# A change to a kernel

A Trainium2 kernel in raw Bass. Each change is traced through the code before it is run; then its result is given, and at the end why.

## The inputs

From the reference program:

~~~python
D_MODEL = 1024
BATCH = 1
SEQ = 512
DEPTH = 2
D_MIX = 1024
M_HEADS = 4
M_HEAD_DIM = 96
M_WIDTH = M_HEADS * M_HEAD_DIM
M_CHUNK = 128
CONV_WIDTH = 4
A_HEADS = 6
A_NOPE = 64
A_ROPE = 32
A_QK_DIM = A_NOPE + A_ROPE
A_V_DIM = 64
A_WIDTH = A_HEADS * A_V_DIM
A_Q_RANK = 256
A_KV_RANK = 128
ROPE_THETA = 10000.0
Q_BLOCK = 128
C_GROUPS = 4
C_GROUP_DIM = 64
C_WIDTH = C_GROUPS * C_GROUP_DIM
C_CHUNK = 128
IN_SIZES = (M_WIDTH, M_WIDTH, M_WIDTH, M_WIDTH, M_HEADS, M_HEADS,
            A_Q_RANK, A_KV_RANK, A_ROPE, C_WIDTH, C_WIDTH)
D_IN = 4 * M_WIDTH + 2 * M_HEADS + A_Q_RANK + A_KV_RANK + A_ROPE + 2 * C_WIDTH
N_GROUPS = 4
EXPERTS_PER_GROUP = 8
N_EXPERTS = N_GROUPS * EXPERTS_PER_GROUP
TOP_K = 2
D_EXPERT = 256
MOE_BLOCK = 256
EPS = 1e-6
N_MEM = 256
HEAD_DIM = 64
ROT_DIM = HEAD_DIM // 4
ROPE_THETA_2 = 500000.0
NEG_INF = -1e30
N_MIXERS = 3
A_HEADS_2 = D_MODEL // HEAD_DIM
A_WIDTH_2 = A_HEADS_2 * HEAD_DIM
A_PATTERNS = ((128, 1), (512, 4), (2048, 16))
def setup_inputs(seed=0):
    out = dict(first_inputs(seed))
    for name, value in second_inputs(seed + 1).items():
        if name != "x":
            out[name + "_2"] = value
    return out
def setup_inputs(seed=0):
    import zlib
    import numpy as np
    out = dict(_drawn_inputs(seed))
    spreads = {}
    factors = {'m_conv_b': 3.65,
     'a_q_norm': 4.406,
     'a_kv_norm': 2.764,
     'a_q_head_norm': 5.742,
     'a_k_head_norm': 4.276,
     'c_v_norm': 8.0,
     'c_b_s': 2.912,
     'ffn_norm': 3.095,
     'b_group': 8.0,
     'b_expert': 5.574,
     'b_lam_q1_2': 64.0,
     'b_lam_k1_2': 64.0,
     'b_lam_q2_2': 200.0,
     'b_lam_k2_2': 8.0,
     'mem_pre_g_2': 3.049,
     'ffn_post_g_2': 3.163,
     'b_sub_g_2': 19.262}
    for name, (base, spread) in spreads.items():
        noise = np.random.default_rng([zlib.crc32(name.encode()), seed]).standard_normal(out[name].shape)
        drawn = base * np.exp(spread * noise) if base else spread * noise
        out[name] = jnp.asarray(drawn.astype(out[name].dtype))
    for name, factor in factors.items():
        out[name] = (out[name] * factor).astype(out[name].dtype)
    return out
~~~

## The kernel

This version passes the check below. Parts that the changes do not touch are left out, as marked.

~~~python
import concourse.bass as bass
from concourse import mybir
from contextlib import ExitStack
P = 128
D = 1024
S = 512
TT = S // P
KC = D // P
LAYERS = 2
BANK = 512
EPS = 1e-6
M_HEADS, M_DIM = 4, 96
# ... lines 13 to 20 left out
C_GROUPS, C_DIM = 4, 64
# ... lines 22 to 26 left out
N_EXP = N_GROUPS * PER_GROUP
D_EXP = 256
HALF = P // 2
PAIRS = N_EXP // 2
SPILL = 2 * S // (HALF + 1)
# ... lines 32 to 37 left out
FF = 2816
FC = FF // P
# ... lines 40 to 46 left out
CONSTS, CONST_W = layout([
# ... lines 48 to 50 left out
CONST_MAIN = CONSTS["dilated"][0]
# ... lines 52 to 60 left out
def program(nc, a):
# ... lines 62 to 64 left out
    V, A, G, T = nc.vector, nc.scalar, nc.gpsimd, nc.tensor
    ctx = ExitStack()
    with ctx:
        def sb(name, width, dt=f32):
            return ctx.enter_context(nc.sbuf_tensor(name, [P, width], dt))
        def sem(name):
            return ctx.enter_context(nc.semaphore(name))
        x_all = sb("x_res", TT * D)
        RING = 4096
        ring = sb("ring_feat", 2 * RING + KC * S)
# ... lines 75 to 77 left out
        big = sb("big", 12288)
# ... lines 79 to 83 left out
        rows = sb("rows", 3 * S)
        route_i = sb("route_i", 2 * N_BLK + SPILL + 1, i32)
        ps = ctx.enter_context(nc.psum_tensor("ps", [P, 8, BANK], f32))
        x = x_all[:, :].rearrange("p (t d) -> p t d", t=TT)
        featv = feat.rearrange("p (c s) -> p c s", c=KC)
# ... lines 89 to 97 left out
        def view(buf, at, *shape):
            n = 1
            for s in shape:
                n *= s
            v = buf[:, at:at + n]
            if len(shape) == 1:
                return v
            names = "abcd"[:len(shape)]
            left = " ".join(names)
            return v.rearrange(f"p ({left}) -> p {left}", **{k: s for k, s in zip(names, shape)})
# ... lines 108 to 127 left out
        w_loaded = [sem("w_slot0_loaded"), sem("w_slot1_loaded")]
        bank_full = sem("bank_full")
        bank_read_dve, bank_read_act = sem("bank_read_dve"), sem("bank_read_act")
        normed_out = sem("normed_out")
        up_loaded = [[sem(f"up{s}_half{h}_loaded") for h in range(2)] for s in range(2)]
# ... lines 133 to 136 left out
        rows_turned, rowsT_ready, up_full, silu_ready = sem("rows_turned"), sem("rowsT_ready"), sem("up_full"), sem("silu_ready")
        hidden_ready, hidden_turned, hiddenT_ready = sem("hidden_ready"), sem("hidden_turned"), sem("hiddenT_ready")
        down_full, y_copied = sem("down_full"), sem("y_copied")
        spill = [{k: sem(f"spill{l}_{k}") for k in ("w", "rows", "turned", "rowsT", "up", "silu", "hidden", "hturned", "hiddenT",
# ... lines 141 to 150 left out
        count = {}
        def take(engine, what, n=1):
            at = count.get((engine, what), 0)
            count[(engine, what)] = at + n
            return at
        def bcast(ap, shape):
            return ap.to_broadcast(shape)
        reads_of, freed_by, slot_free, y_squares = {}, {}, [], []
        total = {"act": 0, "dve": 0}
        where, ring_state, handle, mix_start = {}, {"base": 0, "banks": list(range(8))}, {}, []
        def open_bank(pe, reader=None, until=None):
            q = take("pe", "bank")
            banks = ring_state["banks"]
            before = q - len(banks)
            if before >= ring_state["base"]:
                for s, n in freed_by[before]:
                    pe.wait_ge(s, n)
            frees = [] if until is None else [until]
            for e, s in (("act", bank_read_act), ("dve", bank_read_dve)):
                if reader in (e, "both"):
                    total[e] += 1
                    frees.append((s, total[e]))
            freed_by[q] = frees
            reads_of[q] = dict(total)
            where[q] = banks[(q - ring_state["base"]) % len(banks)]
            return ps[:, where[q], :]
        def bank_of(q):
            return ps[:, where[q], :]
        def set_ring(pe, banks):
            reads_settled("pe", pe)
            ring_state["base"], ring_state["banks"] = count.get(("pe", "bank"), 0), list(banks)
# ... lines 182 to 192 left out
        def pe_bank(pe, job, reader=None):
# ... lines 194 to 202 left out
        def read_bank(name, eng, read, reader=None):
# ... lines 204 to 231 left out
        def ring_slot(n, kc, width):
            return view(ring, (n % 2) * RING, kc, width)
# ... lines 234 to 253 left out
        def scale_x(act, j, t, buf):
            act.wait_ge(n_root, j + 1)
            A.activation(buf[:, t, :], x[:, t, :], ACT.Copy, scale=x_ss(j)).then_inc(n_scaled, 1)
        def turn_x(name, eng, t):
            j0, buf, gain = late[name]
            j = j0 - count.get((name, "raw"), 0) + t
            if name == "pe":
                eng.wait_ge(n_scaled, j0 + t + 1)
                banks = [open_bank(eng, until=(n_feat, j + 1)) for b in range(2)]
# ... lines 263 to 274 left out
        def feat_ready(pe, t):
            pe.wait_ge(n_feat, late["pe"][0] - count.get(("pe", "raw"), 0) + t + 1)
        def entry_norm(name, eng, buf, gain, added=None):
# ... lines 278 to 298 left out
        wk = cst[:, CONST_MAIN:CONST_W]
# ... lines 300 to 323 left out
        def product(bank, lhs, rhs, n):
            for k in range(n):
                yield T.matmul(bank, lhs(k), rhs(k), start=k == 0, stop=k == n - 1)
# ... lines 327 to 452 left out
        def conv_silu(name, eng, l):
            if name == "act":
                eng.wait_ge(conv_done, (l + 1) * QK_TILES)
                A.activation(conv[M], conv[M], ACT.Silu).then_inc(silu_done, 1)
        def up_tile(name, eng, l, t):
# ... lines 458 to 500 left out
            if name == "act":
                eng.wait_ge(bank_full, f + 1)
                A.activation(v_lat[:, t, :], bank, ACT.Copy).then_inc(bank_read_act, 1)
            if name == "pool":
# ... lines 505 to 509 left out
                G.tensor_tensor(out=ss, in0=ss, in1=bcast(stat[:, 255:256], [P, 12]), op=ALU.pow).then_inc(head_root, 1)
# ... lines 511 to 558 left out
        def a_turn(name, eng, l, u):
            width = (u % TT + 1) * P
            reader = "act" if u % 2 else "dve"
# ... lines 562 to 568 left out
            if name == reader:
# ... lines 570 to 572 left out
                if name == "act":
                    A.activation(dst, src, ACT.Copy).then_inc(bank_read_act, 1)
                else:
                    V.tensor_copy(dst, src).then_inc(bank_read_dve, 1)
        def a_output(name, eng, l, u):
# ... lines 578 to 580 left out
            if name == "pe":
                reader = "act" if u % 2 else "dve"
                eng.wait_ge(bank_read_act if u % 2 else bank_read_dve, reads_of[at["probT", u]][reader])
# ... lines 584 to 674 left out
        def tok_tile(name, eng, l, kind, t, w):
            width = 2 * C_WIDTH if kind == "uv" else M_WIDTH
            reader = "act" if t % 2 else "dve"
# ... lines 678 to 682 left out
            if name == reader:
# ... lines 684 to 688 left out
                if name == "act":
                    A.activation(dst, src, ACT.Copy).then_inc(bank_read_act, 1)
# ... lines 691 to 717 left out
        def gating_mix(name, eng, l):
# ... lines 719 to 721 left out
            for g in range(C_GROUPS):
                q, f = next_bank(name, "dve")
                cols = slice(g * C_DIM, (g + 1) * C_DIM)
# ... lines 725 to 733 left out
        def norm_sums(name, eng, l, src, n, w, sq, ss, ready):
# ... lines 735 to 741 left out
            if name == "pool":
# ... lines 743 to 745 left out
                G.tensor_tensor(out=ss, in0=ss, in1=stat[:, 255:256].unsqueeze(2).to_broadcast([P, TT, n]), op=ALU.pow).then_inc(out_root, 1)
# ... lines 747 to 754 left out
        def out_turn(name, eng, l, src, c, chunk, k):
            reader = "act" if chunk % 2 else "dve"
# ... lines 757 to 761 left out
            if name == reader:
                eng.wait_ge(bank_full, f + 1)
                copier(name, featv[:, chunk, :], S, p1(l, "out_g")[:, chunk:chunk + 1])(bank_of(q)).then_inc(
                    bank_read_act if name == "act" else bank_read_dve, 1)
        def mixing(name, eng, l):
            def slot(width):
                n = take(name, "ring")
                if name == "pe":
                    eng.wait_ge(w_loaded[n % 2], 16 * (n // 2 + 1))
# ... lines 771 to 903 left out
        def gate_outputs(name, eng, l):
            if name == "dve":
                eng.drain()
                eng.wait_ge(sigmoid_done, l + 1)
                for h in range(M_HEADS):
                    cols = slice(h * M_DIM, (h + 1) * M_DIM)
                    m = V.tensor_tensor(o_gate[:, :, cols], o_gate[:, :, cols], m_raw(h), ALU.mult)
                m.then_inc(m_gated, 1)
        def first_out(name, eng, l, m_norm):
            def slot():
                n = take(name, "ring")
                if name == "pe":
                    eng.wait_ge(w_loaded[n % 2], 16 * (n // 2 + 1))
                return ring_slot(n, KC, 512)
            def products(bank, t, w, chunks):
                for k in chunks:
                    m = T.matmul(bank, featv[:, k, t * P:(t + 1) * P], w[:, k, :], start=k == 6, stop=k == 2)
                return m
# ... lines 922 to 926 left out
            if name == "pe":
                y_squares.extend([0] * TT)
                banks = [open_bank(eng, until=(half_added, l * TT + t + 1)) for t in range(TT)]
                for k in early:
                    reader = "act" if k % 2 else "dve"
                    eng.wait_ge(bank_read_act if k % 2 else bank_read_dve, reads_of[at["outT", k]][reader])
# ... lines 933 to 943 left out
            for t in range(TT):
                f = take(name, "full")
                if name == "pe":
                    products(banks[t], t, w, tail).then_inc(bank_full, 1)
# ... lines 948 to 958 left out
            for t in range(TT):
# ... lines 960 to 968 left out
                if name == "pe":
                    products(halves[t], t, w, order[5:8]).then_inc(bank_full, 1)
# ... lines 971 to 991 left out
        R_A, R_B, R_C = 6 * D + 256, 2 * D, 5 * D
# ... lines 993 to 1002 left out
        low, high = view(tmp, R_B + 584, 2 * TT), view(tmp, R_B + 592, 2 * TT)
        in_block = view(tmp, R_B + 600, 2 * TT, N_BLK)
        g_exp, e_exp = view(tmp, R_B + 848, TT, N_GROUPS), view(tmp, R_B + 864, TT, N_EXP)
        shares, s_group, s_pair, gate = view(tmp, R_B + 992, 2 * TT), view(tmp, R_B + 1000, TT), view(tmp, R_B + 1004, TT), view(tmp, R_B + 1008, TT)
# ... lines 1007 to 1010 left out
        def turn_raw(name, eng, y0, t):
            for b, reader in enumerate(("act", "dve")):
# ... lines 1013 to 1018 left out
                if name == reader:
                    eng.wait_ge(bank_full, f + 1)
                    dst, src = featv[:, 4 * b:4 * b + 4, t * P:(t + 1) * P], bank_of(q).rearrange("p (k s) -> p k s", k=4)
                    if name == "act":
                        A.activation(dst, src, ACT.Copy).then_inc(bank_read_act, 1)
# ... lines 1024 to 1031 left out
        def route_tile(name, eng, l, j0, t):
# ... lines 1033 to 1048 left out
            if name == "act":
                eng.wait_ge(bank_read_dve, reads_of[q]["dve"])
                A.activation(raw[:, t, :], bank, ACT.Copy, scale=x_ss(j0 + t)).then_inc(bank_read_act, 1)
# ... lines 1052 to 1065 left out
        def mem_scale(act, l):
            act.wait_ge(mem_root, l + 1)
            for t in range(MT):
                A.activation(mem[:, t, :], mem[:, t, :], ACT.Copy, scale=mem_ss[:, t:t + 1]).then_inc(mem_scaled, 1)
# ... lines 1070 to 1090 left out
        def key_job(name, eng, l, c, i, w):
# ... lines 1092 to 1096 left out
            if name == "act":
                eng.wait_ge(bank_full, f + 1)
                A.activation(kv_stage(l, c)[:, i * N_MEM:(i + 1) * N_MEM], bank, ACT.Copy).then_inc(bank_read_act, 1)
        def value_job(name, eng, l, c, t, w, part=None):
            first, last = (0, KC) if part is None else (part * KC // 2, (part + 1) * KC // 2)
# ... lines 1102 to 1122 left out
        def first_keys(name, eng, l, jobs):
            n = count[(name, "ring")] - 1
            w = ring_slot(n, KC, 512)
            for i in jobs:
                if name == "pe" and i == 0:
                    eng.wait_ge(w_loaded[n % 2], 16 * (n // 2 + 1))
# ... lines 1129 to 1218 left out
        def mark(dve):
# ... lines 1220 to 1225 left out
            for j in range(2 * TT):
                V.tensor_scalar(hot_slot(j), c_("slots"), low[:, j:j + 1], None, ALU.is_equal).then_inc(slots_hot, 1)
# ... lines 1228 to 1334 left out
        def expert_loads(sp, l):
            for p in range(2, PAIRS):
                for h, freed in enumerate((up_half, up_full)):
                    sp.wait_ge(freed, l * PAIRS + p - 1)
                    load_up(sp, l, p, h)
                sp.wait_ge(down_full, l * PAIRS + p - 1)
# ... lines 1341 to 1344 left out
        def experts(name, eng, l):
# ... lines 1346 to 1362 left out
            def copy_rows(p):
                eng.wait_ge(rows_turned, g0 + p + 1)
                if p >= 2:
                    eng.wait_ge(up_full, g0 + p - 1)
# ... lines 1367 to 1371 left out
            def up(p):
                s, u = p % 2, 2 + p % 2
                eng.wait_ge(rowsT_ready, g0 + p + 1)
                if p >= 2:
                    eng.wait_ge(hidden_ready, g0 + p - 1)
# ... lines 1377 to 1383 left out
                m.then_inc(up_full, 1)
            def silu(p):
                eng.wait_ge(up_full, g0 + p + 1)
                if p >= 1:
                    eng.wait_ge(hidden_ready, g0 + p)
                A.activation(e_sg, ps[:, 2 + p % 2, 0:D_EXP], ACT.Silu).then_inc(silu_ready, 1)
            def multiply(p):
                eng.wait_ge(silu_ready, g0 + p + 1)
                if p >= 1:
                    eng.wait_ge(hidden_turned, g0 + p)
                V.tensor_tensor(e_h, e_sg, ps[:, 2 + p % 2, D_EXP:2 * D_EXP], ALU.mult).then_inc(hidden_ready, 1)
            def turn_hidden(p):
                eng.wait_ge(hidden_ready, g0 + p + 1)
# ... lines 1397 to 1418 left out
            def copy_y(p):
# ... lines 1420 to 1423 left out
                A.activation(e_y[s], ps[:, 6:8, :].rearrange("p b n -> p (b n)"), ACT.Copy).then_inc(y_copied, 1)
# ... lines 1425 to 1471 left out
        def spill_turn(name, eng, l, b):
# ... lines 1473 to 1480 left out
            if name == "pool":
                eng.indirect_dma_start(out=e_x[0], out_offset=None, in_=a["normed"],
                                       in_offset=bass.IndirectOffsetOnAxis(ap=slots_tok[:, PAIRS + b:PAIRS + b + 1], axis=0),
                                       bounds_check=S - 1, oob_is_err=False).then_inc(f["rows"], 16)
# ... lines 1485 to 1489 left out
            if name == "pe":
                eng.wait_ge(f["rows"], 16 * (b + 1))
# ... lines 1492 to 1498 left out
                m.then_inc(f["up"], 1)
                eng.wait_ge(f["hidden"], b + 1)
# ... lines 1501 to 1510 left out
            if name == "dve":
# ... lines 1512 to 1518 left out
                V.tensor_tensor(e_h, e_sg, ps[:, 2, D_EXP:2 * D_EXP], ALU.mult).then_inc(f["hidden"], 1)
                eng.wait_ge(f["hturned"], b + 1)
                V.tensor_copy(e_hT, ps[:, 4, 0:2 * P].rearrange("p (k s) -> p k s", k=2)).then_inc(f["hiddenT"], 1)
            if name == "act":
                eng.wait_ge(f["up"], b + 1)
                A.activation(e_sg, ps[:, 2, 0:D_EXP], ACT.Silu).then_inc(f["silu"], 1)
                eng.wait_ge(f["down"], b + 1)
                A.activation(e_y[0], ps[:, 6:8, :].rearrange("p b n -> p (b n)"), ACT.Copy).then_inc(f["copied"], 1)
        def pairs_complete(eng, l):
            for s in (rows_turned, rowsT_ready, up_full, hidden_ready, hidden_turned, hiddenT_ready, down_full, y_copied):
                eng.wait_ge(s, (l + 1) * PAIRS)
            for s in y_stored:
                eng.wait_ge(s, 16 * (l + 1) * PAIRS // 2)
        def spilled(name, eng, l):
            eng.wait_ge(spill_known, l + 1)
            used = eng.value_load(spill_used[0:1, 0:1], min_val=0, max_val=SPILL)
# ... lines 1535 to 1544 left out
            if name == "pool":
                for s in range(2):
                    eng.wait_ge(y_stored[s], 16 * (PAIRS // 2) * (l + 1))
                eng.nop().then_inc(rows_home, 1)
# ... lines 1549 to 1678 left out
        def dilated_act(act):
            def queries(c):
# ... lines 1681 to 1683 left out
                A.activation(l_qT[c % 2], ps[:, 7, :], ACT.Copy, scale=float(HD) ** -0.5).then_inc(l_qT_ready, 1)
# ... lines 1685 to 1690 left out
            def copy_probs(n):
# ... lines 1692 to 1694 left out
                A.activation(l_probT[n % 4][:, 0], ps[:, 4, :].rearrange("p (s q) -> p s q", s=TT), ACT.Copy).then_inc(l_probT_act, 1)
            def finish(c):
                act.wait_ge(l_out, (c + 1) * TT)
                A.activation(featv[:, c, :], ps[:, 6, :], ACT.Copy).then_inc(l_out_read, 1)
# ... lines 1699 to 1875 left out
        def differential_act(act, l):
            def queries(c):
# ... lines 1878 to 1880 left out
                A.activation(d_qT[c % 2], ps[:, 7, :], ACT.Copy, scale=float(HD) ** -0.5).then_inc(l_qT_ready, 1)
# ... lines 1882 to 1889 left out
            def copy_diff(n):
# ... lines 1891 to 1893 left out
                A.activation(d_probT[n % 3], ps[:, 4, :].rearrange("p (s q) -> p s q", s=TT), ACT.Copy).then_inc(d_probT_ready, 1)
# ... lines 1895 to 1903 left out
            def copy_out(c):
                act.wait_ge(d_out_turned, c + 1)
                A.activation(featv[:, c, :], ps[:, 7, :], ACT.Copy, scale=p2(l, "sub_g")).then_inc(d_outT, 1)
# ... lines 1907 to 1995 left out
        def mix_projection(name, eng, l):
            for c in range(6):
                n = take(name, "ring")
                w = ring_slot(n, KC, 512)
                if name == "pe":
                    eng.wait_ge(w_loaded[n % 2], 16 * (n // 2 + 1))
                for t in range(TT):
# ... lines 2003 to 2016 left out
                    if name == "dve" and c == 4:
                        if t == 0:
                            eng.wait_ge(bank_read_act, reads_of[count[("dve", "bank")] - 2]["act"])
# ... lines 2020 to 2033 left out
        def add_tile(name, eng, y, j, t, buf, nxt):
# ... lines 2035 to 2039 left out
            if name == "dve":
                eng.drain()
                eng.wait_ge(y_root, y + 1 - 2 * LAYERS * TT)
# ... lines 2043 to 2047 left out
        def read_y(name, eng, y, t, half, buf, post, q=None):
            cols = slice(half * 512, (half + 1) * 512)
# ... lines 2050 to 2056 left out
            if name == "dve":
                eng.wait_ge(bank_read_act, reads_of[q]["act"])
                V.tensor_tensor(buf[:, t, cols], bank, post[:, cols], ALU.mult).then_inc(bank_read_dve, 1)
        begun = {}
        def out_begin(pe):
            n = take("pe", "ring")
            set_ring(pe, range(8))
            pe.wait_ge(w_loaded[n % 2], 16 * (n // 2 + 1))
# ... lines 2065 to 2067 left out
        def out_products(pe, t, ks):
            for k in ks:
                assert k == begun["next"][t]
                m = T.matmul(begun["banks"][t], featv[:, k, t * P:(t + 1) * P], begun["w"][:, k, :], start=k == 0, stop=k == KC - 1)
                begun["next"][t] = k + 1
            return m
        def out_projection(name, eng, l, post, nxt, attended=False):
            buf = view(big, 0 if attended else 8192, TT, D)
# ... lines 2076 to 2081 left out
            for half in range(2):
                going = bool(begun) and half == 0
                if name != "pe" or not going:
                    n = take(name, "ring")
                    w = ring_slot(n, KC, 512)
                    if name == "pe":
                        eng.wait_ge(w_loaded[n % 2], 16 * (n // 2 + 1))
                for t in range(TT):
                    if name == "pe" and going:
                        out_products(eng, t, range(begun["next"][t], KC)).then_inc(bank_full, 1)
                        take(name, "full")
                    elif name == "pe":
                        def job(bank, t=t, w=w):
                            for k in range(KC):
                                yield T.matmul(bank, featv[:, k, t * P:(t + 1) * P], w[:, k, :], start=k == 0, stop=k == KC - 1)
# ... lines 2097 to 2099 left out
                    elif name != "pool":
# ... lines 2101 to 2108 left out
        def memory_queries(name, eng, l):
            first, second = slice(0, 2 * P), slice(2 * P, 4 * P)
            def products(bank, w, f, tokens):
                for k in range(KC):
                    m = T.matmul(bank[:, tokens], w[:, k, (f % 4) * P:(f % 4 + 1) * P], featv[:, k, tokens], start=k == 0, stop=k == KC - 1)
                return m
            for half in range(2):
                n = take(name, "ring")
                w = ring_slot(n, KC, 512)
                banks = {}
                if name == "pe":
                    eng.wait_ge(w_loaded[n % 2], 16 * (n // 2 + 1))
                    if half == 0:
                        feat_ready(eng, 1)
                for i in range(4):
                    f = 4 * half + i
                    reader = "act" if f % 2 else "dve"
                    if name == "pe":
                        banks[i] = count.get(("pe", "bank"), 0), open_bank(eng, reader)
                        if half == 0:
                            products(banks[i][1], w, f, first)
                        else:
                            products(banks[i][1], w, f, slice(0, S)).then_inc(bank_full, 1)
                            take(name, "full")
                    elif name != "pool":
                        banks[i] = take(name, "bank")
                    if half == 0 and i == 1:
                        turn_x(name, eng, TT - 1)
                if name == "pe" and half == 0:
                    feat_ready(eng, TT - 1)
                    for i in range(4):
                        products(banks[i][1], w, i, second).then_inc(bank_full, 1)
                        take(name, "full")
                elif name in ("act", "dve"):
                    for i in range(4):
                        f = 4 * half + i
                        full = take(name, "full")
                        if name == ("act" if f % 2 else "dve"):
                            eng.wait_ge(bank_full, full + 1)
                            copier(name, m_qT[:, f, :], S, float(X_DIM) ** -0.5)(bank_of(banks[i])).then_inc(
# ... lines 2149 to 2154 left out
        def memory_attention_pe(pe, l):
            u0, h0 = l * X_UNITS, l * X_HEADS
            def scores(n):
                h, t = divmod(n, TT)
# ... lines 2159 to 2206 left out
        def memory_attention_act(act, l):
# ... lines 2208 to 2214 left out
            def copy_probs(n):
                h, t = divmod(n, TT)
# ... lines 2217 to 2219 left out
                A.activation(x_probTs[h % 2][:, :, t * P:(t + 1) * P], ps[:, 2 + n % 2, 0:N_MEM]
                             .rearrange("p (s q) -> p s q", s=MT), ACT.Copy).then_inc(x_probT, 1)
            def finish(h):
                act.wait_ge(x_out, h0 + h + 1)
                A.activation(featv[:, 2 * h:2 * h + 2, :], ps[:, 4 + 2 * (h % 2):6 + 2 * (h % 2), :], ACT.Copy).then_inc(x_out_read, 1)
            for i in range(X_UNITS + 4):
                if i < X_UNITS:
                    expo(i)
                if 0 <= i - 2 < X_UNITS:
                    copy_probs(i - 2)
                if i >= 7 and i % TT == 3:
                    finish(i // TT - 1)
        def memory_attention(name, eng, l):
            if name == "pe":
                memory_attention_pe(eng, l)
            if name == "dve":
                memory_attention_dve(eng, l)
# ... lines 2237 to 2243 stand in the diff
                for kk in range(KC):
                    m = T.matmul(bank[:, tokens], w[:, kk, o:o + P], featv[:, kk, tokens], start=kk == 0, stop=kk == KC - 1)
                return m
            def silu(k, gq, f):
                if name == "act":
                    eng.wait_ge(bank_full, f + 1)
                    if k >= 2:
                        eng.wait_ge(bank_read_dve, reads_of[up_at[l, k - 2]]["dve"])
                    A.activation(ff_gate[k % 2], bank_of(gq), ACT.Silu).then_inc(bank_read_act, 1)
            def multiply(k, gq, uq, f):
                if name == "dve":
                    eng.wait_ge(bank_full, f + 1)
                    eng.wait_ge(bank_read_act, reads_of[gq]["act"])
                    V.tensor_tensor(hidden[:, k, :], ff_gate[k % 2], bank_of(uq), ALU.mult).then_inc(bank_read_dve, 1)
            for blk in range(FC // 2):
                n = take(name, "ring")
                w = ring_slot(n, KC, 512)
                if name == "pe":
                    eng.wait_ge(w_loaded[n % 2], 16 * (n // 2 + 1))
                if name == "pe" and blk == 0:
                    first, second, banks = slice(0, 2 * P), slice(2 * P, 4 * P), []
                    feat_ready(eng, 1)
                    for i in range(2):
                        for o, reader in ((i * P, "act"), (256 + i * P, "dve")):
                            banks.append((open_bank(eng, reader), o))
                            up_at[l, i] = count[("pe", "bank")] - 1
                            products(banks[-1][0], w, o, first)
                        if i == 0:
                            turn_x(name, eng, TT - 1)
                    feat_ready(eng, 3)
# ... lines 2274 to 2286 stand in the diff
                        at.append(take(name, "bank", 2))
                        if blk == 0 and i == 0:
                            turn_x(name, eng, TT - 1)
                    for i in range(2):
# ... lines 2291 to 2296 stand in the diff
            post, nxt = p2(l, "ffn_post"), None if l == LAYERS - 1 else p2(l + 1, "mix_g")
            y0 = take(name, "y", TT)
            j0 = 0 if nxt is None else take(name, "norm", TT)
            banks = {}
# ... lines 2301 to 2308 stand in the diff
            for k0, part in DOWN_PARTS:
                n = take(name, "ring")
                w = ring_slot(n, part, D)
# ... lines 2312 to 2318 stand in the diff
                                for half in range(2):
                                    m = product(k0 + j, j, t, half, w)
                        m.then_inc(bank_full, 1)
                if not final:
                    take(name, "full")
                    slot_done(name)
                    continue
                for t in range(TT):
                    for half in range(2):
                        if name == "pe":
                            for j in range(part):
                                m = product(k0 + j, j, t, half, w)
                            m.then_inc(bank_full, 1)
                            take(name, "full")
                        elif name != "pool":
                            read_y(name, eng, y0 + t, t, half, buf, post, first + 2 * t + half)
                    if name == "pe":
                        y_squares.append(reads_of[first + 2 * t + 1]["act"])
                    add_tile(name, eng, y0 + t, j0 + t, t, buf, nxt)
                    if nxt is not None:
# ... lines 2339 to 2385 left out
        def run(name, eng):
            handle[name] = eng
            if name == "pool":
                G.memset(stat[:, 255:256], -0.5)
                eng.drain()
                G.tensor_tensor(out=stat[:, 254:255], in0=stat[:, 255:256], in1=stat[:, 255:256], op=ALU.mult)
                eng.drain()
                G.tensor_tensor(out=stat[:, 254:255], in0=stat[:, 254:255], in1=stat[:, 255:256], op=ALU.pow)
# ... lines 2394 to 2396 left out
            for l in range(LAYERS):
                if name == "pe":
                    set_ring(eng, range(6))
                    mix_start.append((count.get(("pe", "bank"), 0), count.get(("pe", "full"), 0)))
                count[(name, "bank")], count[(name, "full")] = mix_start[l]
# ... lines 2402 to 2411 left out
                if name == "pe":
                    moe_ring.append(count[("pe", "ring")] - 1)
# ... lines 2414 to 2419 left out
                if name == "pe":
                    spilled(name, eng, l)
                    eng.wait_ge(y_copied, (l + 1) * PAIRS)
                    set_ring(eng, range(8))
# ... lines 2424 to 2430 left out
                eng.dma_start(cst[:, CONST_MAIN:], a["consts"][:, CONST_MAIN:]).then_inc(par2_loaded[1], 16)
                eng.dma_start(par[1][:, 0:PAR2_W], a["par2"][1]).then_inc(par2_loaded[1], 16)
            for l in range(LAYERS):
                mix_projection(name, eng, l)
                if l == 0:
                    dilated(name, eng, l)
                    qkv_free[0] = (l_out, UNITS)
                else:
                    differential(name, eng, l)
                    qkv_free[1] = (d_out_turned, KC)
                out_projection(name, eng, l, "mix_post", "mem_g", attended=True)
                memory_queries(name, eng, l)
                memory_attention(name, eng, l)
# ... lines 2444 to 2449 stand in the diff
        l_probT_act, l_probT_dve = sem("l_probT_act"), sem("l_probT_dve")
        l_out, l_out_read = sem("l_out"), sem("l_out_read")
        d_max, d_squared, d_sums, d_out_scaled = sem("d_max"), sem("d_squared"), sem("d_sums"), sem("d_out_scaled")
        d_out_turned, d_outT = sem("d_out_turned"), sem("d_outT")
        lam_sums, lam_exps, lam_ready = sem("lam_sums"), sem("lam_exps"), sem("lam_ready")
        d_weighed, d_mixed, d_turned, d_probT_ready = sem("d_weighed"), sem("d_mixed"), sem("d_turned"), sem("d_probT_ready")
        d_read = sem("d_read")
        block = ctx.enter_context(nc.Block())
        @block.tensor
        def _(pe):
            pe.wait_ge(ident_loaded, 16)
            run("pe", pe)
        @block.vector
# ... lines 2463 to 2474 left out
        def _(sp):
# ... lines 2476 to 2481 left out
            def load(src, kc, width):
# ... lines 2483 to 2485 left out
                sp.dma_start(ring_slot(n, kc, width), src).then_inc(w_loaded[n % 2], 16)
                n += 1
            def load_columns(src, widths, kc=KC, first=0):
                at = sum(widths[:first])
                for width in widths[first:]:
                    load(src[:, :, at:at + width], kc, width)
                    at += width
            for l in range(LAYERS):
# ... lines 2494 to 2519 left out
                sp.wait_ge(up_full, (l + 1) * PAIRS)
                if l + 1 < LAYERS:
# ... lines 2522 to 2526 left out
            for l in range(LAYERS):
                load_columns(a["w_mix_in"][l], [512] * 6, first=1 if l == 0 else 0)
# ... lines 2529 to 2532 left out
                load_columns(a["w_gate_up"][l], [512] * (FC // 2))
                for k0, part in DOWN_PARTS:
                    load(a["w_down"][l][:, k0:k0 + part, :], part, D)
            out_tiles = a["out"].rearrange("(t p) d -> p t d", p=P)
            for t in range(TT):
                sp.wait_ge(x_added, count[("dve", "y")] - TT + t + 1)
                sp.dma_start(out_tiles[:, t, :], x[:, t, :]).then_inc(out_stored, 16)
            sp.wait_ge(out_stored, 16 * TT)
def host_layout(inp):
# ... lines 2542 to 2559 left out
    causal[:, S - P:] = np.where(j <= i, 0.0, -1e30)
    gap = np.abs((np.arange(TT)[None, :, None] * P + np.arange(P)[:, None, None]) - np.arange(S)[None, None, :])
    times = (gap <= 64) * 1 + ((gap <= 256) & (gap % 4 == 0)) * 1 + (gap % 16 == 0) * 1
    lnc = np.where(times > 0, np.log(np.maximum(times, 1)), -1e30).astype(np.float32)
# ... lines 2564 to 2568 left out
    consts = pack(CONSTS, CONST_W, dict(
        ident=np.eye(P), ones=np.ones((P, P)), before=(i < j) * 1.0, upto=(i <= j) * 1.0, later=np.where(i <= j, 0.0, -1e30), causal=causal,
# ... lines 2571 to 2577 left out
    w_ukv = v["a_w_ukv"].reshape(LAYERS, A_KV_RANK, A_HEADS, 2, A_V).transpose(0, 1, 3, 2, 4).reshape(LAYERS, A_KV_RANK, -1)
    par1 = []
    for l in range(LAYERS):
# ... lines 2581 to 2594 left out
    for l in range(LAYERS):
# ... lines 2596 to 2600 left out
    w13 = np.concatenate([v["w1"], v["w3"]], axis=3).reshape(LAYERS, N_EXP, KC, P, 2 * D_EXP)
    w13 = np.ascontiguousarray(w13.transpose(0, 1, 3, 2, 4)).reshape(LAYERS, N_EXP, P, -1)
    w2 = v["w2"].reshape(LAYERS, N_EXP, 2, P, D).transpose(0, 1, 3, 2, 4)
    gu = v["w_gate_up_2"].reshape(LAYERS, D, 2, FF // 256, 256).transpose(0, 1, 3, 2, 4).reshape(LAYERS, D, 2 * FF)
    return dict(
# ... lines 2606 to 2610 left out
        w13=w13, w2=np.ascontiguousarray(w2).reshape(LAYERS, N_EXP, P, -1),
# ... lines 2612 to 2631 left out
~~~

## The check

Each version is built for the chip and then run in the instruction-level simulator with its race detector on. The run must end, and the outputs must be finite and agree with the reference within bounds. A version can fail by a data race, a semaphore race, a deadlock, NaN or inf, wrong values, a read of memory that it has not written, or a refusal by the build. The simulator fills memory that was never written with NaN and refuses most reads of bytes that still belong to an earlier tile.

## Change 1, to the kernel above

~~~diff
--- before.py
+++ after.py
@@ -2237,7 +2237,112 @@
             if name == "act":
                 memory_attention_act(eng, l)
         hidden = view(tmp, 0, FC, S)
-        ff_gate = [view(big, i * S, S) for i in range(2)]
+        ff_gate = [view(wk, i * S, S) for i in range(2)]
+        LO, HI = slice(0, S // 2), slice(S // 2, S)
+        quarters = [view(wk, i * 256, 256) for i in range(8)] + [view(rows, i * 256, 256) for i in range(4)]
+        feat_diff = [view(big, i * 1024, KC // 2, 256) for i in range(4)]
+        w_sum = [[view(big, 4096 * (1 + b) + i * 1024, KC // 2, 256) for i in range(4)] for b in range(2)]
+        G_FULL, G_ACT, G_DVE = LAYERS * PAIRS, LAYERS * PAIRS, LAYERS * PAIRS
+        P1_P2, P6_, P7_P5, P4_P3 = range(4)
+        P1_READ, P7_READ, P5_READ, LOW_SILU, HIGH_SILU = range(5)
+        LOW_GATE, U2_READY, HIGH_GATE, LOW_UP, LOW_DONE, HIGH_DONE = range(6)
+        U3_READY, HIGH_UP, U4_READY = range(3)
+        FAST = FC - 2
+        def g_full(n, i):
+            return G_FULL + 4 * n + i + 1
+        def g_act(n, i):
+            return G_ACT + 5 * n + i + 1
+        def g_dve(n, i):
+            return G_DVE + 6 * n + i + 1
+        def g_pool(n, i):
+            return 3 * n + i + 1
+        def feature_differences(dve):
+            lo, hi = featv[:, 0:KC // 2, :], featv[:, KC // 2:KC, :]
+            t1, t2, t3, t4 = feat_diff
+            dve.drain()
+            V.tensor_tensor(t1, lo[:, :, HI], lo[:, :, LO], ALU.subtract)
+            V.tensor_tensor(t3, hi[:, :, HI], lo[:, :, HI], ALU.subtract)
+            dve.drain()
+            V.tensor_tensor(t2, hi[:, :, HI], t1, ALU.subtract)
+            dve.drain()
+            V.tensor_tensor(t4, hi[:, :, LO], t2, ALU.subtract).then_inc(blocks_summed, 1)
+        def weight_sums(dve, n, w, b):
+            gate, up = w[:, :, 0:256], w[:, :, 256:512]
+            lo, hi = slice(0, KC // 2), slice(KC // 2, KC)
+            s1, s2, s3, s4 = w_sum[b % 2]
+            dve.wait_ge(w_loaded[n % 2], 16 * (n // 2 + 1))
+            V.tensor_tensor(s1, up[:, lo, :], up[:, hi, :], ALU.add)
+            V.tensor_tensor(s3, gate[:, lo, :], up[:, lo, :], ALU.subtract)
+            dve.drain()
+            V.tensor_tensor(s2, s1, gate[:, lo, :], ALU.subtract)
+            dve.drain()
+            V.tensor_tensor(s4, gate[:, hi, :], s2, ALU.subtract).then_inc(blocks_summed, 1)
+        def fast_chunk(name, eng, l, k, w, after_u2=None):
+            b, i = divmod(k, 2)
+            n = l * FAST + k - 2
+            cols = slice(i * P, (i + 1) * P)
+            p1_, p7_, p5_, u2, low, high = quarters[6 * (n % 2):6 * (n % 2) + 6]
+            first, second = [[ps[:, q, h * 256:(h + 1) * 256] for q in fast_banks[l][n % 2]] for h in range(2)]
+            if name == "pe":
+                gate, up = w[:, :, cols], w[:, :, 256 + i * P:256 + (i + 1) * P]
+                s1, s2, s3, s4 = (v[:, :, cols] for v in w_sum[b % 2])
+                t1, t2, t3, t4 = feat_diff
+                lo, hi = slice(0, KC // 2), slice(KC // 2, KC)
+                def product(to, lhs, rhs):
+                    for j in range(KC // 2):
+                        m = T.matmul(to, lhs[:, j, :], rhs[:, j, :], start=j == 0, stop=j == KC // 2 - 1)
+                    return m
+                if k >= 4:
+                    eng.wait_ge(hidden_ready, g_dve(n - 2, LOW_UP))
+                product(first[0], gate[:, lo, :], featv[:, lo, LO])
+                product(second[0], gate[:, hi, :], featv[:, hi, LO]).then_inc(up_full, 1)
+                eng.wait_ge(blocks_summed, l * (FC // 2) + b + 1)
+                product(first[1], s2, t2).then_inc(up_full, 1)
+                product(first[2], s3, t3)
+                product(second[2], s1, t1).then_inc(up_full, 1)
+                product(first[3], up[:, hi, :], t4)
+                product(second[3], s4, featv[:, hi, HI]).then_inc(up_full, 1)
+            if name == "act":
+                if k == 2:
+                    eng.wait_ge(bank_read_dve, reads_of[up_at[l, 1]]["dve"])
+                if n >= 2:
+                    eng.wait_ge(outer_added, g_pool(n - 2, U4_READY))
+                    eng.wait_ge(hidden_ready, g_dve(n - 2, HIGH_DONE))
+                eng.wait_ge(up_full, g_full(n, P1_P2))
+                A.activation(p1_, first[0], ACT.Copy).then_inc(silu_ready, 1)
+                eng.wait_ge(up_full, g_full(n, P7_P5))
+                A.activation(p7_, first[2], ACT.Copy).then_inc(silu_ready, 1)
+                A.activation(p5_, second[2], ACT.Copy).then_inc(silu_ready, 1)
+                eng.wait_ge(hidden_ready, g_dve(n, LOW_GATE))
+                A.activation(low, low, ACT.Silu).then_inc(silu_ready, 1)
+                eng.wait_ge(hidden_ready, g_dve(n, HIGH_GATE))
+                A.activation(high, high, ACT.Silu).then_inc(silu_ready, 1)
+            if name == "dve":
+                eng.wait_ge(silu_ready, g_act(n, P1_READ))
+                V.tensor_tensor(low, p1_, second[0], ALU.add).then_inc(hidden_ready, 1)
+                eng.wait_ge(up_full, g_full(n, P6_))
+                V.tensor_tensor(u2, p1_, first[1], ALU.add).then_inc(hidden_ready, 1)
+                if after_u2 is not None:
+                    after_u2()
+                eng.wait_ge(up_full, g_full(n, P4_P3))
+                eng.wait_ge(outer_added, g_pool(n, U4_READY))
+                V.tensor_tensor(high, p5_, second[3], ALU.add).then_inc(hidden_ready, 1)
+                V.tensor_tensor(hidden[:, k, LO], p7_, first[3], ALU.add).then_inc(hidden_ready, 1)
+                eng.wait_ge(silu_ready, g_act(n, LOW_SILU))
+                eng.drain()
+                V.tensor_tensor(hidden[:, k, LO], hidden[:, k, LO], low, ALU.mult).then_inc(hidden_ready, 1)
+                eng.wait_ge(outer_added, g_pool(n, HIGH_UP))
+                eng.wait_ge(silu_ready, g_act(n, HIGH_SILU))
+                V.tensor_tensor(hidden[:, k, HI], hidden[:, k, HI], high, ALU.mult).then_inc(hidden_ready, 1)
+            if name == "pool":
+                eng.wait_ge(hidden_ready, g_dve(n, U2_READY))
+                eng.wait_ge(silu_ready, g_act(n, P5_READ))
+                G.tensor_tensor(out=p7_, in0=p7_, in1=u2, op=ALU.add).then_inc(outer_added, 1)
+                eng.drain()
+                G.tensor_tensor(out=hidden[:, k, HI], in0=p7_, in1=p5_, op=ALU.add).then_inc(outer_added, 1)
+                eng.drain()
+                G.tensor_tensor(out=p5_, in0=p5_, in1=u2, op=ALU.add).then_inc(outer_added, 1)
+        fast_banks = {}
         up_at = {}
         def gate_up(name, eng, l):
             def products(bank, w, o, tokens):
@@ -2274,13 +2379,22 @@
                     for bank, o in banks:
                         products(bank, w, o, second).then_inc(bank_full, 1)
                         take(name, "full")
-                elif name == "pe":
+                    used = [where[q] for q in range(count[("pe", "bank")] - 8, count[("pe", "bank")])]
+                    fast_banks[l] = [used[0:4], used[4:8]]
+                elif blk:
+                    if name == "pe" and blk == 1:
+                        for q in range(count[("pe", "bank")] - 8, count[("pe", "bank")]):
+                            for r, at_least in freed_by[q]:
+                                eng.wait_ge(r, at_least)
                     for i in range(2):
-                        for o, reader in ((i * P, "act"), (256 + i * P, "dve")):
-                            bank = open_bank(eng, reader)
-                            products(bank, w, o, slice(0, S)).then_inc(bank_full, 1)
-                            take(name, "full")
-                        up_at[l, 2 * blk + i] = count[("pe", "bank")] - 1
+                        ahead = None
+                        if name == "dve" and i and blk + 1 < FC // 2:
+                            def ahead(n=n + 1, b=blk + 1):
+                                weight_sums(eng, n, ring_slot(n, KC, 512), b)
+                        fast_chunk(name, eng, l, 2 * blk + i, w, ahead)
+                    if name == "pe":
+                        eng.nop().then_inc(bank_full, 1)
+                    take(name, "full")
                 elif name != "pool":
                     at = []
                     for i in range(2):
@@ -2291,6 +2405,9 @@
                         f = take(name, "full", 2)
                         silu(2 * blk + i, at[i], f)
                         multiply(2 * blk + i, at[i], at[i] + 1, f + 1)
+                        if name == "dve" and i == 0:
+                            feature_differences(eng)
+                            weight_sums(eng, n + 1, ring_slot(n + 1, KC, 512), 1)
                 slot_done(name)
         def down_projection(name, eng, l):
             buf = qkv[:, :, 2 * D:3 * D]
@@ -2301,8 +2418,14 @@
             first = 0 if name == "pool" else count[(name, "bank")]
             if name in ("act", "dve"):
                 take(name, "bank", 2 * TT)
+            last_fast = (l + 1) * FAST - 1
+            if name == "pe":
+                set_ring(eng, fast_banks[l][1 - last_fast % 2] + fast_banks[l][last_fast % 2])
             def product(k, j, t, half, w):
                 if (t, half) not in banks:
+                    if len(banks) % 4 == 0:
+                        n = last_fast - 1 + len(banks) // 4
+                        eng.wait_ge(hidden_ready, g_dve(n, LOW_UP))
                     banks[t, half] = open_bank(eng, "both")
                 return T.matmul(banks[t, half], hidden[:, k, t * P:(t + 1) * P], w[:, j, half * 512:(half + 1) * 512],
                                 start=k == 0, stop=k == FC - 1)
@@ -2312,7 +2435,10 @@
                 final = k0 + part == FC
                 if name == "pe":
                     eng.wait_ge(w_loaded[n % 2], 16 * (n // 2 + 1))
-                    eng.wait_ge(bank_read_dve, reads_of[up_at[l, 1 if k0 == 0 else FC - 1]]["dve"])
+                    if k0 == 0:
+                        eng.wait_ge(bank_read_dve, reads_of[up_at[l, 1]]["dve"])
+                    else:
+                        eng.wait_ge(hidden_ready, g_dve(last_fast, HIGH_DONE))
                     if not final:
                         for j in range(part):
                             for t in range(TT):
@@ -2444,6 +2570,7 @@
                 out_projection(name, eng, l, "mem_post", "ffn_g")
                 gate_up(name, eng, l)
                 down_projection(name, eng, l)
+        blocks_summed, outer_added = sem("blocks_summed"), sem("outer_added")
         l_q_turned, l_qT_ready, l_k_turned, l_kT_ready = sem("l_q_turned"), sem("l_qT_ready"), sem("l_k_turned"), sem("l_kT_ready")
         l_scores, l_masked, l_probs, l_inverted = sem("l_scores"), sem("l_masked"), sem("l_probs"), sem("l_inverted")
         l_scaled, l_probs_turned = sem("l_scaled"), sem("l_probs_turned")
~~~

### Trace

1. Hunks, in order.
 - Hunk 1: `ff_gate` moves from `big` to `wk`. New regions are `quarters` (8×256 in `wk`, 4×256 in `rows`), `feat_diff` (`big` 0..4096) and `w_sum` (`big` 4096..12288). New helpers are `feature_differences`, `weight_sums` and `fast_chunk`, on `up_full`, `silu_ready`, `hidden_ready`, `blocks_summed` and `outer_added`.
 - Hunk 2: blocks 1..10 of `gate_up` use `fast_chunk` on eight fixed banks; a PE `nop` increments `bank_full` once per block.
 - Hunk 3: block 0 on DVE makes the first sums.
 - Hunks 4, 5: `down_projection` resets the ring order and waits on `hidden_ready`.
 - Hunk 6: two semaphores are created.

2. Is the algebra right? Take A11 = gate lo, A12 = gate hi, A21 = up lo, A22 = up hi, and B11..B22 = features (lo LO, lo HI, hi LO, hi HI).
 - The code has s1 = A21+A22, s2 = s1−A11, s3 = A11−A21, s4 = A12−s2; t1 = B12−B11, t2 = B22−t1, t3 = B22−B12, t4 = B21−t2.
 - t4 is the negative of Winograd's term, and the code adds P4.
 - U2 = P1+P6, U3 = U2+P7, U4 = U2+P5; low = P1+P2, high = U4+P3, up LO = U3+P4, up HI = U3+P5. These are the four products required, so values agree.

3. Do the counts match? `FAST` is 20 and `FC // 2` is 11.
 - Per chunk, PE adds 4 to `up_full`, ACT 5 to `silu_ready`, DVE 6 to `hidden_ready`, Pool 3 to `outer_added`, in the enumerated orders.
 - The printed expert code adds `LAYERS * PAIRS` to each of the first three beforehand; that is 32, the offset.
 - `blocks_summed` gains 1 for features and 10 for blocks 1..10, so 11 per layer. Block 1 waits for 2, block 10 for 11, and layer 1's block 1 for 13. These agree.

4. Can the engines wait in a circle?
 - Chunk 0: PE fills P1/P2; ACT copies P1; DVE makes low, then u2 after P6; Pool needs u2 and P5; DVE needs U4. ACT's low SiLU needs only LOW_GATE, and its high SiLU HIGH_GATE.
 - Middle chunk n=10: ACT waits on n=8, which DVE finished before starting chunk 10; PE waits on LOW_UP of 8.
 - The `ahead` sums wait for the next ring slot, whose predecessor block is already issued by PE. No cycle appears.

5. Are PSUM banks shared by two engines at once? `first` and `second` are the halves of one bank.
 - Bank 0: `up_full` follows both products, ACT reads the first half, and DVE reads the second only after P1_READ.
 - Bank 1 is read by DVE, bank 2 by ACT alone, bank 3 by DVE alone after P4_P3.
 - The second group's `start` clears bits but not the first group's finished data, as the Trainium skill's PSUM page states.
 - Chunk n+2 waits for LOW_UP of n, DVE's last PSUM read; ACT's reads precede it through Pool's P5_READ wait and U4_READY. Closed.

6. Are the bank handovers right?
 - At block 1 PE waits for `freed_by` of the last eight banks: four from block 0 and four from earlier ring uses, distinct in a ring of eight.
 - In down, `last_fast` is 19 or 39, so even-chunk banks come first. The first opening waits LOW_UP of 18 (or 38) and the fifth LOW_UP of 19 (or 39).

7. Is `hidden` complete when down reads it? The k0 = 0 part waits for `up_at[l, 1]`, then LOW_UP of the second-last chunk. That cumulative value includes HIGH_DONE of every chunk before it, hence k up to 19. Later parts wait for the last HIGH_DONE. Closed.

8. Do the SBUF overlays hold?
 - `ff_gate` shares `quarters` 0..3; `if k == 2:` makes ACT wait for the multiply of k=1. For n ≥ 2, ACT waits for U4_READY and HIGH_DONE of n−2, covering p1_, p7_, p5_ and high.
 - `w_sum` of block b+1 overwrites that of b−1 only after P6 of block b's second chunk, and matmuls complete in order.
 - `w_sum[1]` ends at 12288, exactly the width of `big`.
 - `feature_differences` follows `multiply(0)`, whose `bank_full` comes after `feat_ready(eng, 3)`.
 - Other readers of `wk`, `rows` and `big` in left-out lines cannot be checked.

9. Same-engine dependencies and operands.
 - DVE drains between t1 and t2, t2 and t4, s1 and s2, s2 and s4, and before the in-place LO product. Pool drains between its three adds, including before overwriting p5_, which its second add reads.
 - Pool touches only SBUF. Each DVE add has at most one PSUM input. Closed.

10. What frees a weight slot? Formerly each matmul group of a block carried `then_inc(bank_full, 1)`. Now the end of the block reads `eng.nop().then_inc(bank_full, 1)` followed by `take(name, "full")` and `slot_done(name)`.
 - The body of `slot_done` is left out. The `take` keeps the "full" count in step with the nop, and no other printed increment tells SP that the block is over: `up_full` is waited on by SP only for the expert pairs.
 - The last `fast_chunk` issues four matmuls with `up[:, hi, :]` from the ring slot, then four with s4, then the nop.
 - The Trainium skill's PSUM page says a nop is a sequencer instruction: its increment can fire while an earlier matmul is in flight, and it is not a completion signal.

11. Does another wait cover that gap? Take block 1, k=3. PE's last wait inside it is `blocks_summed`, before the P4 matmuls. The `up_full` increment on P3 is a true completion, but it goes to ACT and DVE. DVE's reads of the slot are covered, since PE waited for `blocks_summed` before the nop; PE's own reads are not. If the slot is freed by this count, the DMA for block 3 may write the ring while the P4 matmuls still read it. Blocks 2..10 repeat the pattern, where a load follows.

12. Weighing. Algebra, counts, banks and the DVE/Pool ordering close. The one open place is the weight slot released by a PE nop, an unordered DMA write against a matmul read. It depends on `slot_done` using `bank_full` and on the detector treating a nop as the Trainium skill describes. The forecast is a data race; if the nop is held in order behind the matmuls, the version should pass, its riskiest access then being p7_ and p5_ updated in place, closed by `eng.wait_ge(outer_added, g_pool(n, U4_READY))`.

Verdict before the run: it fails with a data race (chance of passing: 46 in 100).

### Result

The version failed with a data race.

~~~text
RaceCondition: Single-core race (core 0)
WRITE(ring_feat) without proper synchronization with prior op READ(ring_feat) which is PE instruction #4043, but this WRITE is only synchronized with PE instructions through #4042. The current op is SDMA packets on HWDGE queue of SP (qSPDynamicHW) engines 0,1,2,3,4,5,6,7,8,9,10,11,12,13,14,15 (#160 on engine 0).
Prior Instruction I-6649 :  PE Matmult wait:S[bank_read_dve]>=260 out=[dt.float32@ps_set+2048:[[4096, 128], [1, 256]]] in=[dt.float32@ring_feat_set+8192:[[12288, 128], [1, 256]], dt.float32@ring_feat_set+4096:[[12288, 128], [1, 128]]] start_tensor_calc=True stop_tensor_calc=False tile_size=(128, 128) tile_position=(0, 0) 
Current Instruction I-19795 :  SP DMACopy wait:S[bank_full]>=409 out=[dt.float32@ring_feat_set+4096:[[12288, 128], [512, 8], [1, 512]]] in=[dt.float32@in_w_gate_up_set+1536:[[5632, 1024], [1, 1], [1, 512]]] queue=qSPDynamicHW mode=Copy oob_is_err=True cce_op=AluOpType.bypass single_packet=False ant_dge_precooked=False  update:S[w_slot1_loaded]+=16
~~~

## Trying a fix

Steps 10 to 12 found it: `bank_full>=409` frees slot 1 for block 3 (source +1536), but the `nop` does not cover block 1's matmul #4043. The increment belongs on `product(first[3], up[:, hi, :], t4)`, PE's last slot reader, whose final matmul carries none.

~~~diff
--- before.py
+++ after.py
@@ -2301,5 +2301,7 @@
                 product(first[2], s3, t3)
                 product(second[2], s1, t1).then_inc(up_full, 1)
-                product(first[3], up[:, hi, :], t4)
+                last = product(first[3], up[:, hi, :], t4)
+                if i:
+                    last.then_inc(bank_full, 1)
                 product(second[3], s4, featv[:, hi, HI]).then_inc(up_full, 1)
             if name == "act":
@@ -2393,6 +2395,4 @@
                                 weight_sums(eng, n, ring_slot(n, KC, 512), b)
                         fast_chunk(name, eng, l, 2 * blk + i, w, ahead)
-                    if name == "pe":
-                        eng.nop().then_inc(bank_full, 1)
                     take(name, "full")
                 elif name != "pool":
~~~

Matmuls complete in program order, so this increment follows every PE read of the slot; DVE's reads precede it through `blocks_summed`. The later s4 product reads only `w_sum` and `featv`. One increment per block remains, matching `take`. The remaining risk is a second fault hidden so far, chiefly in left-out users of `wk`, `rows` and `big`. The printed orderings close, so a pass is more likely than not. Chance of passing: 77 in 100.

The patched version passed the check.

The pass bears out that a matmul's increment in place of the nop's orders the refill behind PE's reads; the patched version was not run on a chip. That 409 is the nop's count rests on the left-out `slot_done`, and the pass agrees. The patch cures the fault and gives up no part of the change. `eng.nop().then_inc(rows_home, 1)` is another case: it follows waits on `y_stored`, which the finished stores raise. What waits on `rows_home` is left out.

## Why change 1 failed

The rule is on the PSUM page that step 10 names: a nop's increment is no completion signal, and the increment belongs on the producing matmul. In the passing kernel each full-width product carried `.then_inc(bank_full, 1)` itself, which protected the slot. A chip could be harmed: the page says the nop can fire with a matmul in flight. Whether the load's latency would hide it was not run.

The trace in hindsight. The forecast was right. Step 10 decided it, by asking what frees a weight slot once the nop replaces the matmuls' increments; step 11 showed that no other wait covers PE's own reads. Both hold. Step 11 took the P4 matmuls of k=3 as the exposed reads, while the message names an earlier one, the first of k=2: for the checker the whole block is unordered. Step 10 rested on the left-out `slot_done`; the printed wait on the load settles that the load waits on `bank_full`. Step 12's doubt, whether the detector holds the nop behind matmuls, is settled too: it does not. Step 8's unseen readers of `wk`, `rows` and `big` drew no complaint in the patched version. Step 6 is inexact on one count: two of its four banks "from earlier ring uses" are opened by `turn_x` within block 0; the eight are still distinct.

To carry over. When a change moves the increment that releases a buffer from an engine instruction to a nop, check whether some completion still orders the reads before the buffer's next write, such as an increment on the last reading instruction or on a drain.
